# A change to a kernel

A Trainium2 kernel in raw Bass. Each change is traced through the code before it is run; then its result is given, and at the end why.

## The inputs

From the reference program:

~~~python
D_MODEL = 1024
BATCH = 1
SEQ = 1024
DEPTH = 1
GRID_W = 64
CTX_LEN = 256
HEAD_DIM = 64
ATTN_WIDTH = D_MODEL // 2
N_Q_HEADS = ATTN_WIDTH // HEAD_DIM
N_KV_HEADS = N_Q_HEADS // 4
Q_PER_KV = N_Q_HEADS // N_KV_HEADS
KV_WIDTH = N_KV_HEADS * HEAD_DIM
WINDOW = 128
BLOCK = 128
ROPE_BASE = 10000.0
RWKV_WIDTH = D_MODEL // 2
RWKV_HEAD_DIM = 64
RWKV_HEADS = RWKV_WIDTH // RWKV_HEAD_DIM
DECAY_LORA = 32
ICLR_LORA = 32
GATE_LORA = 96
RWKV_IN_WIDTH = 3 * RWKV_WIDTH + DECAY_LORA + ICLR_LORA + GATE_LORA
SHORT_CONV = 3
N_BRANCHES = 2
IN_WIDTH = ATTN_WIDTH + 2 * KV_WIDTH + RWKV_IN_WIDTH + N_BRANCHES * D_MODEL
D_FF = 4 * D_MODEL
N_MOD = 6
NORM_EPS = 1e-6
LNX_EPS = 1e-5 * RWKV_HEAD_DIM
IN_SPLITS = [ATTN_WIDTH, ATTN_WIDTH + KV_WIDTH, ATTN_WIDTH + 2 * KV_WIDTH,
             ATTN_WIDTH + 2 * KV_WIDTH + RWKV_IN_WIDTH]
DEPTH_2 = 2
SGU_HEADS = 4
SGU_HEAD_DIM = 64
SGU_W = SGU_HEADS * SGU_HEAD_DIM
CHUNK = 128
FNET_GROUPS = 4
FNET_GROUP_DIM = 64
V_DIM = 128
def setup_inputs(seed=0):
    out = dict(first_inputs(seed))
    for name, value in second_inputs(seed + 1).items():
        if name != "x":
            out[name + "_2"] = value
    return out
def setup_inputs(seed=0):
    import zlib
    import numpy as np
    out = dict(_drawn_inputs(seed))
    spreads = {}
    factors = {'ctx': 4.329,
     'norm1_g': 3.337,
     'sink': 64.0,
     'decay_w0': 3.139,
     'decay_w2': 3.361,
     'k_k': 8.0,
     'k_a': 2.74,
     'lnx_w': 8.0,
     'lnx_b': 8.0,
     'ctx_2': 7.539,
     'c_ctx_2': 3.0,
     'b_ada_2': 4.355,
     'sgu_norm_2': 8.0,
     'b_sgu_2': 8.0,
     'q_lora_norm_2': 8.0,
     'kv_lora_norm_2': 8.0,
     'q_norm_2': 8.0,
     'k_norm_2': 8.0}
    for name, (base, spread) in spreads.items():
        noise = np.random.default_rng([zlib.crc32(name.encode()), seed]).standard_normal(out[name].shape)
        drawn = base * np.exp(spread * noise) if base else spread * noise
        out[name] = jnp.asarray(drawn.astype(out[name].dtype))
    for name, factor in factors.items():
        out[name] = (out[name] * factor).astype(out[name].dtype)
    return out
~~~

## The kernel

This version passes the check below. Parts that the changes do not touch are left out, as marked.

~~~python
from contextlib import ExitStack
import numpy as np
import concourse.bass as bass
from concourse import mybir
F32 = mybir.dt.float32
I32 = mybir.dt.int32
U32 = mybir.dt.uint32
F32R = mybir.dt.float32r
ALU = mybir.AluOpType
ACT = mybir.ActivationFunctionType
AX = mybir.AxisListType
P = 128
D = 1024
# ... lines 14 to 22 left out
EPS = 1e-6
# ... lines 24 to 31 left out
    def sb(self, name, shape, dt=F32, side="left"):
        return self.stack.enter_context(self.nc.sbuf_tensor(f"{self.name}_{name}", shape, dt, side=side))
    def ps(self, name, shape, dt=F32):
        return self.stack.enter_context(self.nc.psum_tensor(f"{self.name}_{name}", shape, dt))
    def sem(self, name):
        self.sems.append(self.nc.alloc_semaphore(name=f"{self.name}_{name}"))
        return self.sems[-1]
# ... lines 39 to 46 left out
    def __init__(self, eng, sem, i=None, per=0):
        self.eng, self.sem, self.i, self.per, self.n = eng, sem, i, per, 0
# ... lines 49 to 63 left out
        self.parts = 0
    def load(self, eng, *sources):
        self.parts, c = len(sources), 0
# ... lines 67 to 109 left out
    def multiply(self, pe, b, ordinal, rhs, kt, spans, ps, rows=P, ready=None):
        pe.wait_ge(self.split_done[b], ordinal + 1)
        for c, (t0, n) in enumerate(spans):
# ... lines 113 to 131 left out
    W = 512
    BLOCK = 4 * W
    ALL = 6 * D // BLOCK
    def __init__(self, nc, s, ident, conds, w_ada, b_ada, mod, banks, ring=None, part=(0, ALL)):
        self.first, self.BLOCKS = part[0], part[1] - part[0]
        self.LOADS = self.BLOCKS * KT
        self.nc, self.ident, self.conds, self.w_ada, self.b_ada = nc, ident, conds, w_ada, b_ada
# ... lines 139 to 144 left out
        self.rows = s.sb("mod_rows", [P, self.BLOCKS, self.W])
# ... lines 146 to 211 left out
        rows = room[:, 0:TT * D].rearrange("p (t d) -> p t d", t=TT)
        ring = [room[:, (TT + 2 * e) * D:(TT + 2 * e + 2) * D] for e in range(2)] + [
            y[:, 2 * e * D:(2 * e + 2) * D] for e in range(2)]
        more = s.sb("ring", [P, RING - len(ring), 2 * D])
        ring += [more[:, e] for e in range(RING - len(ring))]
        g_rows, g, gain = s.sb("g_rows", [KT, P]), s.sb("g", [P, KT]), s.sb("gain", [P, 2, KT])
        sq, rs, diag = s.sb("sq", [P, D]), s.sb("rs", [P, TT]), s.sb("diag", [P, TT, P])
# ... lines 219 to 222 left out
        squared, mean_done, rooted, inv_done, diag_done = (s.sem("squared"), s.sem("mean"), s.sem("rooted"),
                                                           s.sem("inv"), s.sem("diag"))
# ... lines 225 to 227 left out
        own = [[u for u in range(NU) if (u % 3 == 0) == (e == 0)] for e in range(2)]
# ... lines 229 to 327 left out
    def __init__(self, nc, s, ones, ident, groups, g_vec, ss, bc, work=None):
        self.nc, self.ones, self.ident, self.groups, self.g_vec, self.ss, self.bc = (nc, ones, ident, groups, g_vec,
                                                                                     ss, bc)
# ... lines 331 to 338 left out
        self.work, self.rs = work, s.sb("norm_rs", [P, self.TT])
        self.g_loaded, self.squared, self.added, self.summed, self.mean_done = (
            s.sem("norm_g"), s.sem("norm_squared"), s.sem("norm_added"), s.sem("norm_summed"), s.sem("norm_mean"))
        self.rooted, self.gain_done, self.inv_done, self.spread = (s.sem("norm_rooted"), s.sem("norm_gain"),
                                                                   s.sem("norm_inv"), s.sem("norm_spread"))
# ... lines 344 to 476 left out
        self.nc, self.ident, self.acc, self.gates, self.norm, self.banks = nc, ident, acc, gates, norm, banks
        self.rows = rooms
        assert len(self.rows) == 8
        self.tiles = [(k, t0, n) for t0, n in CHUNKS for k in range(KT)]
        self.loaded, self.turned, self.x_done = s.slots("row", T // P), s.sem("row_turned"), s.sem("x")
# ... lines 482 to 487 left out
        for u, (k, t0, n) in enumerate(self.tiles):
# ... lines 489 to 504 left out
        for u, (k, t0, n) in enumerate(self.tiles):
# ... lines 506 to 514 left out
def final_norm(nc, name, ones, ident, xT, g_vec, ctx, cT, beside):
    with Stage(nc, name) as s:
        rows = s.sb("rows", [P, C // P, D])
        ss, bc, pc = s.ps("ss", [P, 512]), s.ps("bc", [P, 2, 512]), s.ps("pc", [P, C // P, KT, P])
        norm = Norm(nc, s, ones, ident, [(xT, 0, L, xT, None, None)], g_vec, ss, bc)
        side = beside(s, [s.ps("side", [P, 512])[:]])
        row_loaded, turned = s.slots("row"), s.sem("turned")
# ... lines 522 to 566 left out
def add_store(nc, name, ident, xT, acc, gate, out):
    TT = L // P
    with Stage(nc, name) as s:
        rows, res = s.sb("rows", [P, TT, D]), s.sb("res", [P, 4, D])
        gate_row = s.sb("gate_row", [P, D])
        pg, ps = s.ps("pg", [P, D]), s.ps("ps", [P, 3, D])
        row_loaded, gated, gate_ready, turned = (s.slots("row", TT), s.slots("gated"), s.sem("gate_ready"),
                                                 s.sem("turned"))
        spread, done, stored = s.sem("spread"), s.sem("done"), s.slots("stored", 4)
# ... lines 576 to 629 left out
def project_qkv(nc, name, cst, ident, h, w_in, qT, kT, v, spare, ahead):
    NT = 6
    with Stage(nc, name) as s:
# ... lines 633 to 637 left out
        pr = s.ps("pr", [P, 2, 512])
# ... lines 639 to 642 left out
        cos_done, v_done, v_read, chain_sem = s.sem("cos"), s.sem("v"), s.sem("v_read"), s.sem("chain")
# ... lines 644 to 849 left out
def window_attention(nc, name, cst, ident, qT, kT, v, sink, yT, ahead, source):
# ... lines 851 to 863 left out
    def base(n, j):
        return 0 if j == 0 else 1536 - P * len(keys(n, j))
    with Stage(nc, name) as s:
# ... lines 867 to 880 left out
        with nc.Block() as block:
# ... lines 882 to 890 left out
            def _(pe):
                def scores(u):
# ... lines 893 to 899 left out
                    parts = [(0, 256, l0, 256), (1, 1024, l0 + (P if three else 0), 256), (0, 0, c0, C), (1, 1280, c0, C)]
                    if three:
                        parts = [(0, 512, l0 + 256, P)] + parts + [(1, 896, l0, P)]
# ... lines 903 to 923 left out
                def weigh(u):
# ... lines 925 to 929 left out
                    for j in heads:
                        tiles = keys(n, j)
                        first = 0 if j == 0 else 10 - len(tiles)
# ... lines 933 to 954 left out
            def _(act):
                act.wait_ge(ready, 1)
                def exps(u):
# ... lines 958 to 960 left out
                    for j in heads:
                        N, c = P * len(keys(n, j)), base(n, j)
# ... lines 963 to 982 left out
            def _(dve):
# ... lines 984 to 987 left out
                def maxima(u):
# ... lines 989 to 1002 left out
                    for j in heads:
                        N, c = P * len(keys(n, j)), base(n, j)
# ... lines 1005 to 1042 left out
def prepare_recurrence(nc, name, cst, ident, rkv, lora_a, lora_b, k_k, gate_g2, kk, lora_in, g_dram):
    units = [(m, t0, n) for m in range(4) for t0, n in CHUNKS]
    TT = T // P
    first = [m * TT + t0 // P for m, t0, _ in units]
    with Stage(nc, name) as s:
        kvec, g2 = s.sb("kvec", [P, 4]), s.sb("g2", [96, 512])
        pick = s.sb("pick", [P, 2])
        sq, rs = s.sb("sq", [P, 3, 512]), s.sb("rs", [P, 4 * TT, 2])
        hg, gout = s.sb("hg", [96, L]), s.sb("gout", [P, 2, L])
        ss, bc, pg = s.ps("ss", [P, 4 * TT, 2]), s.ps("bc", [P, 3, 512]), s.ps("pg", [P, 2, 2, 512])
        loaded, scaled, squared, summed, picked = (s.sem("loaded"), s.sem("scaled"), s.sem("squared"),
                                                   s.sem("summed"), s.sem("picked"))
        clamped, rooted, inv_done, spread, keys_done = (s.sem("clamped"), s.sem("rooted"), s.sem("inv"),
# ... lines 1056 to 1150 left out
def recurrence(nc, name, eye, masks, reset, lora_w, ka, rkv, kk, lora_in, S, y, w):
# ... lines 1152 to 1166 left out
    with Stage(nc, name) as s:
# ... lines 1168 to 1188 left out
        with nc.Block() as block:
            @block.tensor
            def _(pe):
# ... lines 1192 to 1204 left out
                def turn(i, final):
                    def done(d, ins):
# ... lines 1207 to 1352 left out
            def _(dve):
# ... lines 1354 to 1368 left out
                def queries(i, ahead, d):
# ... lines 1370 to 1372 left out
                    for q, src in enumerate((kk[:, :, t], rkv[:, 0:4, t])):
                        last = nc.vector.tensor_tensor(b["kr"][:, :, :, q], src.rearrange("p m (h i) -> p m h i", i=RCH),
# ... lines 1375 to 1386 left out
                        chains[d](nc.vector.tensor_copy(b["end"], b["e"][:, 0, :, (RCH - 1 if d == 0 else 0)::RCH]))
# ... lines 1388 to 1526 left out
def recurrence_outputs(nc, name, cst, ident, rkv, lora_in, iclr_a0, iclr_a2, k_a, r_k, lnx_w, lnx_b, g_dram, y, ya,
                       beside):
    units = [(m, c) for m in range(4) for c in range(2)]
    LNX_EPS = 1e-5 * 64
    NU = len(units)
    with Stage(nc, name) as s:
# ... lines 1533 to 1535 left out
        sq, bon, a = s.sb("sq", [P, 2, 512]), s.sb("bon", [P, 2, 512]), s.sb("a", [P, 2, 512])
        th, yn = s.sb("th", [P, 2, 2, 512]), s.sb("yn", [P, 2, 512])
        pick, rs = s.sb("pick", [P, 2]), s.sb("rs", [P, 4 * NU, 2])
        pm, pb, pa = s.ps("pm", [P, 512]), s.ps("pb", [P, 512]), s.ps("pa", [P, 2, 512])
        ss = s.ps("ss", [P, 4 * NU, 2])
# ... lines 1541 to 1543 left out
        a_done, mean_done, bon_sum, picked = s.sem("a"), s.sem("mean"), s.sem("bon_sum"), s.sem("picked")
        tanh_done, added, affine, squared, summed = (s.sem("tanh"), s.sem("added"), s.sem("affine"), s.sem("squared"),
                                                     s.sem("summed"))
        centred, bon_done, bonus, eps_done, rooted, inv_done = (s.sem("centred"), s.sem("bon"), s.sem("bonus"),
                                                                s.sem("eps"), s.sem("rooted"), s.sem("inv"))
        spread, mixed, done = s.sem("spread"), s.sem("mixed"), s.sem("done")
# ... lines 1550 to 1553 left out
        bc = [pm[:], pb[:], pa[:, 0], pa[:, 1]]
# ... lines 1555 to 1763 left out
def add_gated(nc, *parts):
    def read_out(m, banks):
        for x, gate, t0, n in parts:
            own = flat(x[:, bass.ds(m, 1), 0:n])
            last = nc.vector.scalar_tensor_tensor(own, flat(banks)[:, t0:t0 + n], gate[:, bass.ds(m, 1)], own,
# ... lines 1769 to 1771 left out
class BranchAhead:
    def __init__(self, nc, name, dram, mats):
# ... lines 1774 to 1776 left out
        self.loaded = nc.alloc_semaphore(name=name + "_loaded")
# ... lines 1778 to 1784 left out
    at = {u: q for q, u in enumerate(UNITS)}
# ... lines 1786 to 1789 left out
        rows = s.sb("rows", [P, 4, D])
# ... lines 1791 to 1885 left out
def mlp(nc, name, ones, ident, groups, g_vec, w_up, w_down, xT, gate):
# ... lines 1887 to 1890 left out
    with Stage(nc, name) as s:
        hid = s.sb("hid_hi", [P, KT, L], F32R), s.sb("hid_lo", [P, KT, L], F32R)
        pos, sq = s.sb("pos", [P, 2, L]), s.sb("sq", [P, L])
        ps = s.ps("ps", [P, 2, 2, 512])
        ss, bc = s.ps("ss", [P, 512]), s.ps("bc", [P, 2, 512])
# ... lines 1896 to 1898 left out
        own = s.sb("norm_room", [P, 2, 512])
# ... lines 1900 to 1911 left out
        with nc.Block() as block:
# ... lines 1913 to 1967 left out
            def _(dve):
# ... lines 1969 to 1974 left out
                def up(b, q, i):
# ... lines 1976 to 1978 left out
                    nc.vector.tensor_tensor(sq[:], pos[:, b], pos[:, b], ALU.mult).then_inc(squared[b], 1)
# ... lines 1980 to 1989 left out
SGU_W, FNET_W, Q_LORA, KV_LORA, ROPE_W = 256, 256, 256, 128, 64
NOPE, VD, MH = 128, 128, 4
QK = NOPE + ROPE_W
MIX_F, MIX_Q = 512, 768
def project_mixers(nc, name, ones, ident, groups, sums_of, w_in, tokens, uT, vn, fT, pq, kvr, norm_parts, norm_rs):
    spans = [x for x in CHUNKS if x[0] < tokens]
    rows = tokens // P
# ... lines 1997 to 2000 left out
    with Stage(nc, name) as s:
        h = tuple(s.sb(x, [P, KT, T], F32R, RIGHT) for x in ("h_hi", "h_lo"))
        sq = s.sb("sq", [P, 2, SGU_W])
        ss = s.sb("ss", [P, rows])
        groups = [(*gr[:3], h, *gr[4:]) for gr in groups]
        bank = s.ps("bank", [P, 8, 512])
        ps, pv = bank[:, 0:6].rearrange("p (a c) t -> p a c t", a=2), bank[:, 6:8]
        FIRST = [[bank[:, c] for c in (0, 1, 2)], [bank[:, c] for c in (7, 3, 4)]]
        more = s.sb("more", [P, 2, 2, 512])
# ... lines 2010 to 2020 left out
        v_done, v_read, sums, eps_done, rooted, inv_done = (s.sem("v_done"), s.sem("v_read"), s.sem("sums"),
                                                            s.sem("eps"), s.sem("rooted"), s.sem("inv"))
        with nc.Block() as block:
# ... lines 2024 to 2043 left out
            def _(pe):
# ... lines 2045 to 2075 left out
                for t in range(rows):
                    if t == 1:
                        pe.wait_ge(latents.mean_done, len(norm_parts))
                    if t >= 2:
                        pe.wait_ge(v_read, t - 1)
# ... lines 2081 to 2085 left out
                    mm.then_inc(v_done, 1)
            @block.scalar
            def _(act):
# ... lines 2089 to 2104 left out
                for t in range(rows):
                    act.wait_ge(v_done, t + 1)
                    nc.scalar.activation(vn[:, t], pv[:, t % 2, 0:SGU_W], ACT.Gelu_apprx_tanh).then_inc(v_read, 1)
                for t in range(rows):
                    if t >= 2:
                        act.wait_ge(sums, t - 1)
                    else:
                        act.wait_ge(v_read, t + 1)
                    act.wait_ge(v_read, rows)
# ... lines 2114 to 2116 left out
                nc.scalar.activation(ss[:], ss[:], ACT.Sqrt).then_inc(rooted, 1)
                latents.roots(act)
            @block.vector
            def _(dve):
# ... lines 2121 to 2131 left out
                nc.vector.tensor_scalar(ss[:], ss[:], 1.0 / SGU_W, EPS, ALU.mult, ALU.add).then_inc(eps_done, 1)
                dve.wait_ge(rooted, 1)
                nc.vector.reciprocal(ss[:], ss[:]).then_inc(inv_done, 1)
                latents.inverses(dve)
                dve.wait_ge(inv_done, 1)
# ... lines 2137 to 2139 left out
class LatentNorms:
    def __init__(self, nc, s, ones, ident, parts, rs, sq, ss):
        self.nc, self.ones, self.ident, self.parts, self.rs, self.sq, self.ss = nc, ones, ident, parts, rs, sq, ss
        self.units = [(i, t0, n) for i, (_, _, _, _, spans) in enumerate(parts) for t0, n in spans]
        self.first = [sum(n for _, _, n in self.units[:u]) // P for u in range(len(self.units))]
        TT = sum(n for _, _, n in self.units) // P
        assert TT == rs.shape[1]
        self.of = [[u for u, x in enumerate(self.units) if x[0] == i] for i in range(len(parts))]
        self.ends = [self.first[us[0]] for us in self.of] + [TT]
        self.squared, self.summed, self.mean_done, self.rooted, self.inv_done = (
            s.sem("lat_squared"), s.sem("lat_summed"), s.sem("lat_mean"), s.sem("lat_rooted"), s.sem("lat_inv"))
# ... lines 2151 to 2168 left out
    def means(self, dve):
        dve.wait_ge(self.summed, len(self.units))
        for i, (_, _, width, _, _) in enumerate(self.parts):
            c = slice(self.ends[i], self.ends[i + 1])
            self.nc.vector.tensor_scalar(self.rs[:, c], self.ss[:, c], 1.0 / width, EPS, ALU.mult, ALU.add
                                         ).then_inc(self.mean_done, 1)
    def roots(self, act):
        act.wait_ge(self.mean_done, len(self.parts))
        self.nc.scalar.activation(self.rs[:], self.rs[:], ACT.Sqrt).then_inc(self.rooted, 1)
    def inverses(self, dve):
        dve.wait_ge(self.rooted, 1)
        self.nc.vector.reciprocal(self.rs[:], self.rs[:]).then_inc(self.inv_done, 1)
    def enter(self, s, bc):
        self.bc, self.g = bc, s.sb("norm_g", [P, len(self.parts), 2])
        self.loaded, self.spread, self.done = s.sem("norm_loaded"), s.sem("norm_spread"), s.sem("norm_done")
# ... lines 2184 to 2187 left out
    def spreads(self, pe):
        for u, (_, _, n) in enumerate(self.units):
            if u >= 2:
                pe.wait_ge(self.done, u - 1)
# ... lines 2192 to 2197 left out
    def scale(self, dve):
        dve.wait_ge(self.loaded, 16 * len(self.parts))
        for u, (i, t0, n) in enumerate(self.units):
            dve.wait_ge(self.spread, u + 1)
            for k in range(self.parts[i][1]):
                own = self.parts[i][0][:, k, t0:t0 + n]
                last = self.nc.vector.scalar_tensor_tensor(own, own, self.g[:, i, k:k + 1], self.bc[:, u % 2, 0:n],
                                                           ALU.mult, ALU.mult)
            last.then_inc(self.done, 1)
class TokenGate:
    def __init__(self, nc, s, ident, uT, vn, sgu_norm, w_sgu, b_sgu, tokens, mixT, pT, pz):
        self.nc, self.ident, self.uT, self.vn, self.mixT, self.pT, self.pz = nc, ident, uT, vn, mixT, pT, pz
        self.sources, self.rows = (sgu_norm, w_sgu, b_sgu), tokens // P
# ... lines 2211 to 2213 left out
        self.loaded, self.turned, self.copied, self.mixed, self.z_done, self.done = (
            s.sem("gate_loaded"), s.sem("gate_turned"), s.sem("gate_copied"), s.sem("gate_mixed"), s.sem("gate_z"),
            s.sem("gate_done"))
# ... lines 2217 to 2232 left out
    def mix(self, pe):
        pe.wait_ge(self.copied, 1)
        for t in range(self.rows):
            if t >= 2:
                pe.wait_ge(self.z_done, t - 1)
            for h in range(4):
                r = slice(h % 2 * 64, h % 2 * 64 + 64)
# ... lines 2240 to 2242 left out
    def apply(self, dve):
        dve.wait_ge(self.loaded, 96)
        for t in range(self.rows):
            dve.wait_ge(self.mixed, t + 1)
            for m in range(2):
                last = self.nc.vector.scalar_tensor_tensor(self.z[:, t % 2, m], self.pz[:, t % 2, m * P:(m + 1) * P],
# ... lines 2249 to 2251 left out
            self.nc.vector.tensor_tensor(self.mixT[:, 0:2, t * P:(t + 1) * P], self.z[:, t % 2],
                                         self.uT[:, :, t * P:(t + 1) * P], ALU.mult).then_inc(self.done, 1)
class Fourier:
    def __init__(self, nc, s, cst, fT, seqs, mixT, sines, pz, pm, py, pmid):
        self.nc, self.cst, self.fT, self.mixT, self.sines = nc, cst, fT, mixT, sines
        self.pz, self.pm, self.py, self.pmid = pz, pm, py, pmid
# ... lines 2258 to 2268 left out
    def load(self, sp):
        sp.dma_start(self.d64[:], self.cst["dft64"]).then_inc(self.loaded, 16)
        with self.nc.allow_non_contiguous_dma("a column more than half a row"):
# ... lines 2272 to 2281 left out
        for q, (t0, n, h, _) in enumerate(self.HT):
# ... lines 2283 to 2287 left out
        for q, (t0, n, h, _) in enumerate(self.HT):
# ... lines 2289 to 2344 left out
    def write(self, dve):
        py, sines = self.py, self.sines
        for q, (t0, n, h, _) in enumerate(self.HT):
            dve.wait_ge(self.sines_read, q + 1)
            to = self.mixT[:, 2:4, t0:t0 + n]
            self.nc.vector.tensor_copy(to[:, :, h:h + 1], self.pmid[:, 0:2].unsqueeze(2))
            self.nc.vector.tensor_tensor(to[:, :, 0:h], py[:, 0:4:2, 0:h], sines[:, q, :, 0:h], ALU.add)
            self.nc.vector.tensor_tensor(to[:, :, n - 1:h:-1], py[:, 0:4:2, 1:h], sines[:, q, :, 1:h], ALU.subtract
                                         ).then_inc(self.written, 1)
def gate_and_fourier(nc, name, cst, ident, norms, gate_of, four_of, spare, n_seq, load_ahead):
    with Stage(nc, name) as s:
        bank = s.ps("bank", [P, 8, 512])
        sines = spare[:, 6 * 512:(6 + 2 * n_seq) * 512].rearrange("p (q m t) -> p q m t", q=n_seq, m=2)
        norms.enter(s, bank[:, 1:3])
        gate = TokenGate(nc, s, ident, *gate_of, bank[:, 3], bank[:, 4:6])
        four = Fourier(nc, s, cst, *four_of, sines, bank[:, 6:8], bank[:, 0], bank[:, 1:5], bank[:, 5])
        with nc.Block() as block:
# ... lines 2362 to 2368 left out
            def _(pe):
# ... lines 2370 to 2373 left out
                pe.wait_ge(norms.done, len(norms.units))
# ... lines 2375 to 2388 left out
            def _(pool):
                four.fold_odd(pool)
def heads(nc, name, cst, ident, kv, wv, v_loaded, room_wv, v, keys, queries, spare):
    parts = (keys, queries)
    units = [(j, t0, n, m) for j, part in enumerate(parts) for t0, n in part[6] for m in range(MH // 2)]
    W = 512
    N = len(units)
    part_end = [sum(1 for x in units if x[0] <= j) for j in range(2)]
# ... lines 2397 to 2405 stand in the diff
        return sum(x in turning for x in turns[:r])
    with Stage(nc, name) as s:
        s.sems.append(v_loaded)
        s.stack.callback(room_wv.close)
        wn = [s.sb(f"wn{j}", [P, parts[j][1], MH, P]) for j in range(2)]
        wr = s.sb("wr", [P, queries[1], 2, P])
        g, gr = s.sb("g", [P, 2]), s.sb("gr", [P, 2])
# ... lines 2413 to 2427 stand in the diff
        mean_done, rooted, inv_done, spread, done = (s.sem("mean"), s.sem("rooted"), s.sem("inv"), s.sem("spread"),
                                                     s.sem("done"))
        chain_sem = s.sem("chain")
        K_LOADS, Q_LOADS = 4 + MH, 3 + 2 * MH
        with nc.Block() as block:
            @block.sync
            def _(sp):
                for j, (part, loaded) in enumerate(zip(parts, (k_loaded, q_loaded))):
                    for h in range(MH):
                        sp.dma_start(wn[j][:, :, h], part[2](h)).then_inc(loaded, 16)
                    if part[3] is not None:
                        for h in range(MH):
                            sp.dma_start(wr[:, :, h // 2, h % 2 * 64:h % 2 * 64 + 64], part[3](h)).then_inc(loaded, 16)
                    with nc.allow_non_contiguous_dma("vectors into columns"):
                        sp.dma_start(g[:, j:j + 1], part[5][0:NOPE].rearrange("(p k) -> p k", k=1)
                                     ).then_inc(loaded, 16)
                        for h in range(2):
                            sp.dma_start(gr[h * 64:h * 64 + 64, j:j + 1],
                                         part[5][NOPE:QK].rearrange("(p k) -> p k", k=1)).then_inc(loaded, 16)
                    if j == 0:
                        sp.dma_start(rot[:], cst["rot2"]).then_inc(k_loaded, 16)
                        for i, t0 in enumerate(tables):
                            sp.dma_start(cos[:, i], cst["cos2"][:, t0:t0 + W]).then_inc(tables_loaded, 16)
                            sp.dma_start(sin[:, i], cst["sin2"][:, t0:t0 + W]).then_inc(tables_loaded, 16)
            @block.tensor
            def _(pe):
                pe.wait_ge(v_loaded, 16)
                for t in range(T // P):
                    if t >= 2:
                        pe.wait_ge(v_read, t - 1)
                    nc.tensor.matmul(pr[:, t % 2], kv[:, 0, t * P:(t + 1) * P], wv[:].rearrange("p h c -> p (h c)"),
                                     start=True, stop=True).then_inc(v_done, 1)
                def pr_free(r):
                    if r < 2:
                        pe.wait_ge(v_read, T // P)
# ... lines 2463 to 2466 left out
                def project_unit(u):
                    j, t0, n, m = units[u]
                    latent, kt = parts[j][:2]
# ... lines 2470 to 2472 left out
                    for h in range(2):
                        for k in range(kt):
                            mm = nc.tensor.matmul(pn[:, u % 2, h, 0:n], wn[j][:, k, 2 * m + h],
                                                  latent[:, k, t0:t0 + n], start=(k == 0), stop=(k == kt - 1))
                    mm.then_inc(nope_done, 1)
                    if projected(u):
                        r = turns.index(u)
                        pr_free(r)
                        for k in range(kt):
                            mm = nc.tensor.matmul(pr[:, r % 2, 0:n], wr[:, k, m], latent[:, k, t0:t0 + n],
                                                  start=(k == 0), stop=(k == kt - 1))
                        mm.then_inc(rope_done, 1)
                def turn(u):
                    n, r = units[u][2], turns.index(u)
                    if not projected(u):
                        pr_free(r)
                    pe.wait_ge(scaled, r + 1)
                    nc.tensor.matmul(pr[:, r % 2, 0:n], rot[:], raw[:, r % 2, 0:n], start=True, stop=True
# ... lines 2491 to 2521 stand in the diff
                for u in range(N):
                    if u + 1 < N:
                        project_unit(u + 1)
                    sums(u)
                    if u in turning:
                        turn(u)
# ... lines 2528 to 2539 stand in the diff
                    act.wait_ge(v_done, t + 1)
                    nc.scalar.activation(v[:, t], pr[:, t % 2], ACT.Copy).then_inc(v_read, 1)
                for u, (j, t0, n, m) in enumerate(units):
                    if u == part_end[0] + 2:
                        roots(act, 0)
                    act.wait_ge(q_loaded if j else k_loaded, 16 * (Q_LOADS if j else K_LOADS))
                    nope, rope = parts[j][7:9]
                    act.wait_ge(kept, u + 1)
                    if u >= 2:
                        act.wait_ge(summed, u - 1)
                    nc.scalar.activation(sq[:, u % 2, :, 0:n], nope[:, 2 * m:2 * m + 2, t0:t0 + n], ACT.Square)
                    r = turns.index(u) if u in turns else None
                    if projected(u):
                        act.wait_ge(rope_done, u - part_end[0] + 1)
                        src = pr[:, r % 2, 0:n]
                    else:
                        src = parts[j][4][:, t0:t0 + n]
                    nc.scalar.activation(sqr[:, u % 2, 0:n], src, ACT.Square).then_inc(squared, 1)
                    if r is not None:
                        if u not in turning:
                            to = rope[:, m, t0:t0 + n]
                        else:
                            to = raw[:, r % 2, 0:n]
                            if r >= 2 and turning_before(r - 1):
                                act.wait_ge(rope_out, turning_before(r - 1))
                        nc.scalar.activation(to, src, ACT.Copy, scale=gr[:, j:j + 1]).then_inc(scaled, 1)
# ... lines 2566 to 2580 stand in the diff
                    dve.wait_ge(nope_done, u + 1)
                    nc.vector.tensor_copy(parts[j][7][:, 2 * m:2 * m + 2, t0:t0 + n], pn[:, u % 2, :, 0:n]
# ... lines 2583 to 2594 stand in the diff
                        keep(u + 1)
                    if u == part_end[0]:
                        means(0)
                    if u == part_end[0] + 3:
                        inverses(0)
                    if u in turning:
                        q, r = turning.index(u), turns.index(u)
                        dve.wait_ge(turned, q + 1)
                        if q >= 2:
                            dve.wait_ge(rope_out, q - 1)
                        nc.vector.tensor_tensor(side[:, q % 2, 0:n], pr[:, r % 2, 0:n], sin[:, t0 // W, 0:n], ALU.mult
                                                ).then_inc(side_done, 1)
                means(1)
                dve.wait_ge(rope_out, len(turning))
                dve.wait_ge(scaled, len(turns))
                dve.wait_ge(k_loaded, 16 * K_LOADS)
                dve.wait_ge(q_loaded, 16 * Q_LOADS)
                for i, u in enumerate(order):
                    j, t0, n, m = units[u]
                    if i == 1:
# ... lines 2615 to 2624 stand in the diff
                pool.wait_ge(tables_loaded, 32 * len(tables))
                for q, u in enumerate(turning):
                    j, t0, n, m = units[u]
                    own = raw[:, turns.index(u) % 2, 0:n]
                    pool.wait_ge(turned, q + 1)
                    chain(nc.gpsimd.tensor_tensor(own, own, cos[:, t0 // W, 0:n], ALU.mult))
                    pool.wait_ge(side_done, q + 1)
                    nc.gpsimd.tensor_tensor(parts[j][8][:, m, t0:t0 + n], own, side[:, q % 2, 0:n], ALU.add
                                            ).then_inc(rope_out, 1)
def attend(nc, name, ident, q_nope, q_rope, k_nope, k_rope, v, q0, blocks, k0, mixT, ahead=None, source=None):
# ... lines 2635 to 2639 left out
    SC = QK ** -0.5
    PAIRS = [(n, hp) for n in range(blocks) for hp in range(MH // 2)]
    heads = (0, 1)
    with Stage(nc, name) as s:
# ... lines 2644 to 2653 left out
        with nc.Block() as block:
            @block.sync
            def _(sp):
                if ahead is not None:
                    ahead.load(sp, source)
            @block.gpsimd
            def _(pool):
                if ahead is not None:
                    ahead.split(pool)
            @block.tensor
            def _(pe):
# ... lines 2665 to 2668 left out
                def scores(u):
                    n, hp = PAIRS[u]
                    t = slice(q0 + n * P, q0 + (n + 1) * P)
# ... lines 2672 to 2677 left out
                    for c, w in key_spans:
                        for j in heads:
                            r = slice(j * 64, j * 64 + 64)
# ... lines 2681 to 2733 left out
            def _(dve):
# ... lines 2735 to 2757 left out
                for u in range(len(PAIRS)):
# ... lines 2759 to 2763 left out
                    for j in heads:
                        dve.wait_ge(sums[j], u + 1)
                        x = u % 2 * 2 + j
                        chain(nc.vector.reciprocal(inv[:, x:x + 1], total[:, j:j + 1]))
# ... lines 2768 to 2778 left out
def first_mixers(nc, cst, ident, ones, a, scratch, mod, next_mod, branches):
    w_in = a["w_in"][0]
    c_rw = WQ + 2 * WKV
    def sb(stack, name, shape, dt=F32):
        return stack.enter_context(nc.sbuf_tensor(name, shape, dt))
    y = branches.enter_context(nc.sbuf_tensor("y", [P, 4, L], F32, side=RIGHT))
    with ExitStack() as recur:
        lora_in = sb(recur, "lora_in", [65, T])
        rkv = sb(recur, "rkv", [P, 12, T])
        with ExitStack() as with_h:
            lora_a, lora_b = flat(y[:])[:, 0:T], flat(y[:])[0:32, T:2 * T]
            h = sb(with_h, "h_hi", [P, KT, T], F32R), sb(with_h, "h_lo", [P, KT, T], F32R)
            first_norm(nc, "first", ident, a["x"][0], a["ctx"][0], a["norm1_g"][0], (a["c"][0], a["c_ctx"]),
# ... lines 2792 to 2815 left out
    def sb(stack, name, shape, dt=F32):
        return stack.enter_context(nc.sbuf_tensor(name, shape, dt))
# ... lines 2818 to 2831 left out
E_N, FE = 16, 512
FT = FE // P
def choose_tokens(nc, name, ones, ident, norm_groups, w_router, groups, idx, gain, quarter_idx, h_dram, acc_dram,
                  load_ahead, beside=None):
    hT = norm_groups[0][3]
    rows = sum(g[1] for g in groups) // P
# ... lines 2838 to 2842 left out
    A, B, X = slice(0, 32), slice(32, 64), slice(64, 96)
    with Stage(nc, name) as s:
# ... lines 2845 to 2850 left out
        first, ahead = s.sb("first", [P, E_N]), s.sb("ahead", [P, E_N])
# ... lines 2852 to 2869 left out
        with nc.Block() as block:
# ... lines 2871 to 2957 left out
            def _(dve):
# ... lines 2959 to 2996 left out
                for part, (t0, _) in zip((A, B, X), SPANS):
                    to = lists[part, :, ::-1] if part == B else lists[part]
# ... lines 2999 to 3043 left out
def run_experts(nc, name, ident, groups, idx, gain, quarter_idx, h_dram, acc_dram, raw_up, w_down):
    caps = [g[2] for g in groups]
    NG = len(groups)
    assert caps in ([P], [P, 32])
# ... lines 3048 to 3053 left out
    with Stage(nc, name) as s:
# ... lines 3055 to 3074 left out
        with nc.Block() as block:
# ... lines 3076 to 3094 left out
            def _(pool):
# ... lines 3096 to 3104 left out
                def scatter(e):
# ... lines 3106 to 3109 left out
                    for n in range(NG):
                        to, y, own = (quarters, ys4, quarter_idx) if n else (acc_dram, ys, idx[:, 0])
# ... lines 3112 to 3266 left out
            def _(dve):
# ... lines 3268 to 3289 left out
                def hidden(e):
                    dve.wait_ge(silu_done, e + 1)
                    last = nc.vector.tensor_tensor(hid[:, 0:FE], act_g[:, 0:FE], pU[:], ALU.mult)
                    if NG == 2:
                        last = nc.vector.tensor_tensor(hid[:, FE:FE + P], act_g[:, FE:FE + P], pC[:, P:2 * P], ALU.mult)
# ... lines 3295 to 3321 left out
def second_layer(nc, cst, ident, ones, a, scratch, layer, before, mod, next_mod, xT, cT):
# ... lines 3323 to 3326 left out
    def sb(stack, name, shape, dt=F32, side="left"):
        return stack.enter_context(nc.sbuf_tensor(nm + name, shape, dt, side=side))
    w_in, w_uq, w_ukv = a["w_in_2"][layer], a["w_uq_2"][layer], a["w_ukv_2"][layer]
    with ExitStack() as mixing:
# ... lines 3331 to 3366 left out
        parts = [(xT, col(mod, 2), 0, L)] + ([] if last else [(cT, col(mod, 2, 1), L, C)])
# ... lines 3368 to 3388 left out
        def sb(name, shape):
            return stack.enter_context(nc.sbuf_tensor(name, shape, F32))
        ident, ones = sb("ident", [P, P]), sb("ones", [P, P])
# ... lines 3392 to 3407 left out
def constants():
# ... lines 3409 to 3412 left out
    row, col = pos // 64, pos % 64
# ... lines 3414 to 3475 left out
~~~

## The check

Each version is built for the chip and then run in the instruction-level simulator with its race detector on. The run must end, and the outputs must be finite and agree with the reference within bounds. A version can fail by a data race, a semaphore race, a deadlock, NaN or inf, wrong values, a read of memory that it has not written, or a refusal by the build. The simulator fills memory that was never written with NaN and refuses most reads of bytes that still belong to an earlier tile.

## Change 1, to the kernel above

~~~diff
--- before.py
+++ after.py
@@ -2397,9 +2397,13 @@
     turns = [u for u, (j, _, _, m) in enumerate(units) if parts[j][4] is None or m == 0]
     turning = [u for u in turns if units[u][1] < L]
     order = [u if parts[units[u][0]][4] is None else u ^ 1 for u in range(N)]
-    first = [sum(x[2] for x in units[:u]) // P for u in range(N)]
-    columns = [0] + [sum(x[2] for x in units[:e]) // P for e in part_end]
+    base = [2 * (u - (part_end[0] if units[u][0] else 0)) for u in range(N)]
+    QUARTERS = range(4)
+    MOST = max(part_end[0], N - part_end[0])
+    assert units[0][2] == W and units[part_end[0]][2] == W
     tables = [t0 for t0, _ in LAT]
+    def part_ends(u):
+        return u + 1 in part_end
     def projected(u):
         return parts[units[u][0]][3] is not None
     def turning_before(r):
@@ -2413,15 +2417,17 @@
         cos, sin, rot = s.sb("cos", [P, 2, W]), s.sb("sin", [P, 2, W]), s.sb("rot", [P, P])
         raw, side = s.sb("raw", [P, 2, W]), s.sb("side", [P, 2, W])
         sqr = s.sb("sqr", [P, 2, W])
-        pick = s.sb("pick", [P, 4, 2])
+        pick = s.sb("pick", [P, 3, 66])
         sq = spare[:, 0:4 * W].rearrange("p (a b t) -> p a b t", a=2, b=2)
-        rs = s.sb("rs", [P, columns[2], 2])
+        rs, couples = s.sb("rs", [P, 2, P]), s.sb("couples", [P, MOST, P])
         bank = s.ps("bank", [P, 8, 512])
         pn = bank[:, 0:4].rearrange("p (a h) t -> p a h t", a=2)
         pr = bank[:, 4:6]
-        ss = [bank[:, 6 + j, 0:2 * (columns[j + 1] - columns[j])].rearrange("p (c h) -> p c h", h=2) for j in range(2)]
+        ss = [bank[:, 6 + j, 0:P] for j in range(2)]
+        bc = bank[:].rearrange("p (a c) (b t) -> p a c b t", a=2, t=P)
         k_loaded, q_loaded, tables_loaded = s.sem("k_loaded"), s.sem("q_loaded"), s.sem("tables")
-        v_done, v_read, picked = s.sem("v_done"), s.sem("v_read"), s.sem("picked")
+        v_done, v_read, cleared, picked = s.sem("v_done"), s.sem("v_read"), s.sem("cleared"), s.sem("picked")
+        coupled = s.sem("coupled")
         nope_done, rope_done, squared, kept = s.sem("nope"), s.sem("rope"), s.sem("squared"), s.sem("kept")
         summed, scaled, turned, side_done, rope_out = (s.sem("summed"), s.sem("scaled"), s.sem("turned"),
                                                        s.sem("side"), s.sem("rope_out"))
@@ -2491,31 +2497,33 @@
                                      ).then_inc(turned, 1)
                 def sums(u):
                     j, _, n, _ = units[u]
+                    w, r = n // 4, base[u]
                     pe.wait_ge(squared, u + 1)
-                    for c in range(n // P):
-                        t = slice(c * P, (c + 1) * P)
-                        for i, (x, p) in enumerate(((sq[:, u % 2, 0, t], 0), (sq[:, u % 2, 1, t], 1),
-                                                    (sqr[:, u % 2, t], 3 - j))):
-                            mm = nc.tensor.matmul(ss[j][:, first[u] - columns[j] + c], x, pick[:, p], start=(i == 0),
-                                                  stop=(i == 2))
+                    for i, (x, row, p) in enumerate(((sq[:, u % 2, 0], r, 0), (sq[:, u % 2, 1], r + 1, 0),
+                                                     (sqr[:, u % 2], r, 2 - j))):
+                        for c in QUARTERS:
+                            mm = nc.tensor.matmul(ss[j][32 * c:32 * c + 32, 0:w], pick[:, p, 32 - row:64 - row],
+                                                  x[:, c * w:(c + 1) * w], start=(r + i == 0),
+                                                  stop=(part_ends(u) and i == 2), tile_position=(0, 32 * c))
                     mm.then_inc(summed, 1)
                 def put_back(j):
                     pe.wait_ge(inv_done, j + 1)
                     for i in range(part_end[0] if j else 0, part_end[j]):
                         u = order[i]
-                        n = units[u][2]
+                        w, r = units[u][2] // 4, base[u]
+                        if i == 1:
+                            pe.wait_ge(mean_done, 2)
                         if i >= 2:
                             pe.wait_ge(done, i - 1)
-                        for h in range(2):
-                            for c in range(n // P):
-                                nc.tensor.matmul(pn[:, i % 2, h, c * P:(c + 1) * P],
-                                                 rs[:, first[u] + c, h:h + 1].to_broadcast([P, P]), ident,
-                                                 start=True, stop=True)
-                        for c in range(n // P):
-                            for h in range(2):
-                                mm = nc.tensor.matmul(pr[h * 64:h * 64 + 64, i % 2, c * P:(c + 1) * P],
-                                                      rs[:, first[u] + c, h:h + 1].to_broadcast([P, 64]), ident,
-                                                      start=True, stop=True, tile_position=(0, h * 64))
+                        for b in range(3):
+                            for c in QUARTERS:
+                                q = slice(32 * c, 32 * c + 32)
+                                if b < 2:
+                                    rows = ident[q, 32 * c + r + b:32 * c + r + b + 1].to_broadcast([32, P])
+                                else:
+                                    rows = couples[q, r // 2]
+                                mm = nc.tensor.matmul(bc[:, i % 2, c, b, 0:w], rows, rs[q, j, 0:w], start=True,
+                                                      stop=True)
                         mm.then_inc(spread, 1)
                 pe.wait_ge(picked, 1)
                 project_unit(0)
@@ -2528,12 +2536,12 @@
                 pe.wait_ge(kept, N)
                 pe.wait_ge(side_done, len(turning))
                 pe.wait_ge(scaled, len(turns))
+                pe.wait_ge(coupled, 4)
                 put_back(0)
                 put_back(1)
             def roots(act, j):
                 act.wait_ge(mean_done, j + 1)
-                own = rs[:, columns[j]:columns[j + 1]]
-                nc.scalar.activation(own, own, ACT.Sqrt).then_inc(rooted, 1)
+                nc.scalar.activation(rs[:, j], rs[:, j], ACT.Sqrt).then_inc(rooted, 1)
             @block.scalar
             def _(act):
                 for t in range(T // P):
@@ -2566,15 +2574,17 @@
                 roots(act, 1)
             @block.vector
             def _(dve):
-                nc.vector.memset(pick[:, 0, 0:1], 1.0)
-                nc.vector.memset(pick[:, 0, 1:2], 0.0)
-                nc.vector.memset(pick[:, 1, 0:1], 0.0)
-                nc.vector.memset(pick[:, 1, 1:2], 1.0)
-                nc.vector.memset(pick[0:64, 2, 0:1], 1.0)
-                nc.vector.memset(pick[64:P, 2, 0:1], 0.0)
-                nc.vector.memset(pick[0:64, 2, 1:2], 0.0)
-                nc.vector.memset(pick[64:P, 2, 1:2], 1.0)
-                nc.vector.memset(pick[:, 3], 0.5).then_inc(picked, 1)
+                nc.vector.memset(pick[:], 0.0).then_inc(cleared, 1)
+                dve.wait_ge(cleared, 1)
+                nc.vector.memset(pick[:, 0, 32:33], 1.0)
+                nc.vector.memset(pick[0:64, 1, 32:33], 1.0)
+                nc.vector.memset(pick[64:P, 1, 33:34], 1.0)
+                nc.vector.memset(pick[:, 2, 32:34], 0.5).then_inc(picked, 1)
+                for c in QUARTERS:
+                    q = slice(32 * c, 32 * c + 32)
+                    nc.vector.tensor_copy(couples[q].rearrange("p a (h i) -> p (a h) i", h=2),
+                                          ident[q, 32 * c:32 * c + 2 * MOST].unsqueeze(2).to_broadcast([32, 2 * MOST, 64])
+                                          ).then_inc(coupled, 1)
                 dve.wait_ge(tables_loaded, 32 * len(tables))
                 def keep(u):
                     j, t0, n, m = units[u]
@@ -2583,12 +2593,10 @@
                                           ).then_inc(kept, 1)
                 def means(j):
                     dve.wait_ge(summed, part_end[j])
-                    nc.vector.tensor_scalar(rs[:, columns[j]:columns[j + 1]], ss[j], 1.0 / QK, EPS, ALU.mult, ALU.add
-                                            ).then_inc(mean_done, 1)
+                    nc.vector.tensor_scalar(rs[:, j], ss[j], 1.0 / QK, EPS, ALU.mult, ALU.add).then_inc(mean_done, 1)
                 def inverses(j):
                     dve.wait_ge(rooted, j + 1)
-                    own = rs[:, columns[j]:columns[j + 1]]
-                    nc.vector.reciprocal(own, own).then_inc(inv_done, 1)
+                    nc.vector.reciprocal(rs[:, j], rs[:, j]).then_inc(inv_done, 1)
                 keep(0)
                 for u, (j, t0, n, m) in enumerate(units):
                     if u + 1 < N:
@@ -2615,10 +2623,13 @@
                         inverses(1)
                     nope, rope = parts[j][7:9]
                     dve.wait_ge(spread, i + 1)
-                    own = nope[:, 2 * m:2 * m + 2, t0:t0 + n]
-                    nc.vector.scalar_tensor_tensor(own, own, g[:, j:j + 1], pn[:, i % 2, :, 0:n], ALU.mult, ALU.mult)
-                    src = rope[:, m if parts[j][4] is None else 0, t0:t0 + n]
-                    nc.vector.tensor_tensor(rope[:, m, t0:t0 + n], src, pr[:, i % 2, 0:n], ALU.mult).then_inc(done, 1)
+                    own = nope[:, 2 * m:2 * m + 2, t0:t0 + n].rearrange("p h (c t) -> p h c t", c=4)
+                    nc.vector.scalar_tensor_tensor(own, own, g[:, j:j + 1],
+                                                   bc[:, i % 2, :, 0:2, 0:n // 4].rearrange("p c h t -> p h c t"),
+                                                   ALU.mult, ALU.mult)
+                    to, src = (rope[:, x, t0:t0 + n].rearrange("p (c t) -> p c t", c=4)
+                               for x in (m, m if parts[j][4] is None else 0))
+                    nc.vector.tensor_tensor(to, src, bc[:, i % 2, :, 2, 0:n // 4], ALU.mult).then_inc(done, 1)
             @block.gpsimd
             def _(pool):
                 chain = Chain(pool, chain_sem)
~~~

### Trace

1. The diff, in order.
   - Index tables: `first` and `columns` go; `base`, `QUARTERS`, `MOST`, an assert and `part_ends` arrive.
   - Buffers: `pick` becomes [P,3,66], `rs` [P,2,128], `couples` [P,MOST,128] is new, `ss[j]` is bank 6+j columns 0:128, and `bc` views all 8 banks. Semaphores `cleared` and `coupled` are new.
   - `sums` writes four 32-partition quadrants of bank 6+j.
   - `put_back` broadcasts through `ident` and `couples` into `bc`, with new waits on `mean_done` and `coupled`.
   - `roots`, `means` and `inverses` work on `rs[:, j]`.
   - The VectorE preamble fills `pick` and `couples`; the final scaling reads `bc`.

2. Shapes. Units are (part, span, m) with m in 0..1. With key spans 512, 512, 256 there are 6 key units. Queries over the latent spans alone give 4, so `part_end` = [6, 10]. `base` is then 0,2,..,10 for keys and 0,2,4,6 for queries, and `MOST` = 6. With three query spans it would be 12 units, and the largest base is still 10. Row base+1 is at most 11, below 32. The assert needs the first unit of each part to be 512 wide, which holds for both cases.

3. Do the `pick` windows place the ones correctly? `pick[:, p, 32 - row:64 - row]` is 32 columns, and stored column 32 lands at output row `row`. Row 11 takes 21:53 and row 0 takes 32:64, both inside 66. For p=1, partitions 0:64 hit row r through column 32 and 64:128 hit r+1 through column 33. For p=2, columns 32:34 are 0.5, feeding r and r+1. The index `2 - j` gives keys the 0.5 form and queries the split form, matching the old `3 - j` meanings. Arithmetic closed.

4. Accumulation bits. `start=(r + i == 0)` is true only for the first matmul of the first unit of a part, once per quarter c. The Trainium skill's PSUM page gives the zero region as the bank times the quadrants written, so quarter c clears quadrant c alone. That matmul writes 32 rows by 128 columns, hence all rows and columns are set. Unit 0, i=1 (row 1) adds into set bits; a middle unit r=4 adds zeros to other rows. Key unit 5 has w=64 and adds to columns 0:64 only; columns 64:128 keep finite sums. Queries use bank 7, so their start cannot clear bank 6. The last stop covers only columns 0:64 for keys; the skill says `last_mm` has no observable effect. The four column tiles share a bank on disjoint partitions, which the skill permits.

5. Can unused rows yield NaN? Rows 12..31 are products with zero, so `means` gives EPS, the root 1e-3 and the reciprocal 1000. The one-hot broadcast multiplies those by 0. Finite throughout.

6. Preamble ordering. The clear increments `cleared`, and `dve.wait_ge(cleared, 1)` precedes the overlapping memsets. Those three are mutually disjoint, and the last increments `picked`; ordering of this in-order engine covers its predecessors. PE has `pe.wait_ge(picked, 1)` before any sum. Start partitions 0 and 64 are quadrant starts.

7. `couples`. Destination `couples[q]` viewed as (a h) by i is [32, 12, 64]; the source `ident[q, 32c:32c+12]`, broadcast by 64, is [32, 12, 64]. For c=3 the columns end at 108. So block a has row 2a in columns 0:64 and row 2a+1 in 64:128 for every quarter. Four copies increment `coupled`, and PE waits for 4. All 128 partitions are written.

8. `put_back` values. Unit r, quarter c, b=0: the stationary is one-hot at partition 32c+r, the moving operand is `rs[q, j, 0:w]`, so every output partition gets `rs[32c+r, j, t]`. b=1 takes the next row. b=2 takes the pair through `couples[q, r // 2]`. Output is bank 4(i%2)+c, columns 128b onward. Token order is c*w+t, equal to the (c t) rearrangement of the destination; for n=256, w=64 also agrees.

9. Row tiles. These matmuls have K=32 from partition 32c. The PSUM page warns that two row tiles may not write one bank at once. Here quarter c always uses bank c or 4+c, so simultaneous row tiles have distinct banks. No `tile_position` is passed. The skill says it must match the operand start partitions, 96 being legal; whether the builder infers it is not in the printed lines. A residual doubt remains about the build.

10. Bank reuse. i=0 writes banks 0-3, whose last reader is `keep`, covered by `kept` N. i=1 writes 4-7: banks 4-5 are freed by `side_done` and `scaled`, with the squares read earlier on ACT and also gated by `squared`. Banks 6-7 hold sums. Could PE overwrite them before `means(1)`? `if i == 1: pe.wait_ge(mean_done, 2)` closes that, since both means have then completed. For i=2, `done` >= 1 frees banks 0-3; i=6 needs 5, covering iterations 0..4; the last, i=9, needs 8. VectorE reads one set while PE writes the other.

11. Deadlock. VectorE issues `means(1)` before its final loop, so `mean_done` 2 does not depend on i=1. ACT `roots(1)` follows, `inverses(1)` runs at i==1 on VectorE before it waits for `spread` 2, and `put_back(1)` waits for `inv_done` 2. The chain is acyclic. `roots(0)` at u=8 and `inverses(0)` at u=9 fit in N=10.

12. `rs` conflicts. `means(1)` touches `rs[:, 1]` while PE may read `rs[:, 0]`; disjoint. The root and reciprocal of each half follow `mean_done` and `rooted`.

13. Final reads. `own` has h, c, t as three free dimensions, as has the `bc` view, and only one input is in PSUM. The advanced details page of the skill allows a read over several PSUM banks. For the keys the rope source stays at m=0, and `order` still handles m=1 first.

14. Space. `couples` is 3072 B, `rs` 1024 against 288 with four query units, `pick` 792 against 32: about 4.6 KB more per partition. The total cannot be formed from the printed lines.

15. Weighing. Each suspicion about values and order closed. The riskiest new access is the i=1 broadcast onto the banks of sums, closed by `pe.wait_ge(mean_done, 2)`. What remains is a build refusal over space or over the implied row position. The forecast is that the version passes.

Verdict before the run: it passes the check (chance of passing: 80 in 100).

### Result

The version was refused by the build.

~~~text
AssertionError: scalar_tensor_tensor: in1 lowers to [[4096, 128], [128, 2], [512, 4], [1, 128]], which has 3 free dimensions of more than one element; the compiler back end takes at most two besides the partition dimension (contiguous dimensions merge: slice or rearrange the operand so that they do, or issue one scalar_tensor_tensor per outer index) (the compiler back end: "ScalarTensorTensor instruction requires 2D or 3D inputs")
  line 3416, in build: second_layer(nc, cst, ident[:], ones[:], a, scratch, layer, None if layer == 0 else mods[layer - 1],
  line 3367, in second_layer: heads(nc, nm + "heads", cst, ident, kv, wv, v_loaded, room_wv, v,
  line 2575, in heads: @block.vector
  line 2627, in _: nc.vector.scalar_tensor_tensor(own, own, g[:, j:j + 1],
~~~

## Trying a fix

The message concerns `in1` of the final `scalar_tensor_tensor`: [4096, 128] is its partition entry, and [128, 2], [512, 4], [1, 128] are head, quarter and token. In `bc`, heads lie 128 columns apart inside a bank and quarters one bank of 512 apart. A quarter's 128 tokens do not run into the next quarter's, so nothing merges and three free dimensions remain, against a limit of two. The change's `.rearrange("p c h t -> p h c t")` view of `bc` set it off; the old `pn[:, i % 2, :, 0:n]` had two. Step 13 counted three and accepted them. A repair must drop the head dimension: one instruction per head leaves (c t) and keeps the bank layout that separates the row tiles. The `couples` copies and the rope `tensor_tensor` have two free dimensions and need nothing.

~~~diff
--- before.py
+++ after.py
@@ -2624,8 +2624,8 @@
                     nope, rope = parts[j][7:9]
                     dve.wait_ge(spread, i + 1)
-                    own = nope[:, 2 * m:2 * m + 2, t0:t0 + n].rearrange("p h (c t) -> p h c t", c=4)
-                    nc.vector.scalar_tensor_tensor(own, own, g[:, j:j + 1],
-                                                   bc[:, i % 2, :, 0:2, 0:n // 4].rearrange("p c h t -> p h c t"),
-                                                   ALU.mult, ALU.mult)
+                    for h in range(2):
+                        own = nope[:, 2 * m + h, t0:t0 + n].rearrange("p (c t) -> p c t", c=4)
+                        nc.vector.scalar_tensor_tensor(own, own, g[:, j:j + 1], bc[:, i % 2, :, h, 0:n // 4],
+                                                       ALU.mult, ALU.mult)
                     to, src = (rope[:, x, t0:t0 + n].rearrange("p (c t) -> p c t", c=4)
                                for x in (m, m if parts[j][4] is None else 0))
~~~

Each head's `in1` is now [512, 4], [1, n // 4], two free dimensions, and `own` has the matching shape. The two instructions write disjoint heads and precede the `tensor_tensor` that increments `done`, so no count changes and no buffer is added. The tensor block was traced before the refusing vector block, which makes a refusal over row positions unlikely there. Hidden risks are the partial last `stop` on key sums and a race seen only in simulation; passing remains likelier. Chance of passing: 82 in 100.

The patched version passed the check.

The patch cures the fault for the check: the build accepts the two per-head instructions and the simulated outputs agree, though the patched version was not run on a chip. The run also settles the forecast's two named risks for this check, the partial last `stop` and a race. It adds no wait and keeps the change's layout, giving up only the single instruction over both heads. No other printed place needs mending. The head dimension was not the only one that could be dropped, as the try has it: one instruction per quarter would leave head and token, also two free dimensions, at the price of four instructions for two.

## Why change 1 failed

The deciding rule is a build limit of the compiler back end: each tensor operand of this instruction may lower to at most two free dimensions besides the partition. `own` meets it, because its tokens are contiguous and c merges with t.

Before the change `pn[:, i % 2, :, 0:n]` kept all of a head's tokens contiguous in one bank, so head and token were the only free dimensions. Spreading the quarters over four banks took that away.

On a chip. The build refuses this version, so no program exists and nothing reaches a chip.

The trace in hindsight. Step 13 went wrong. It counted "h, c, t as three free dimensions, as has the `bc` view", and then took agreement between the two shapes for legality. What it checked was one PSUM input and a read over several banks, never how many free dimensions `scalar_tensor_tensor` accepts. Its count is also wrong for `own` as lowered, which has two. Step 15 then left this refusal out of what remained.

The printed code gave the strides, and writing out the lowered pattern shows that the `bc` view cannot collapse as `own` does. The limit itself is a build rule for this instruction, which the message supplies.

Steps 9 and 14 kept a doubt about the build, over row position and space. The patched version keeps those matmuls and allocations and passes, so neither was a fault. Step 6 speaks of three memsets after the clear where the diff has four; all four are disjoint, so its conclusion stands. The recounted sizes hold for the four query units: 3072 + 736 + 760 = 4568 bytes of growth.

To carry over. When a change permutes or splits an operand of `scalar_tensor_tensor`, write its lowered steps and counts, drop dimensions of one element, merge what is contiguous, and check each tensor operand against the limit of two free dimensions besides the partition. Equal shapes across operands do not show that the instruction takes them.
